# A change to a kernel

A Trainium2 kernel in raw Bass. Each change is traced through the code before it is run; then its result is given, and at the end why.

## The inputs

From the reference program:

~~~python
D_MODEL = 1024
BATCH = 1
SEQ = 256
DEPTH = 1
N_META = 16
EPS = 1e-6
MLA_HEADS = 8
Q_LORA = 384
KV_LORA = 256
QK_NOPE = 64
QK_ROPE = 32
V_DIM = 64
ROPE_BASE = 10000.0
Q_BLOCK = 128
LRU_WIDTH = D_MODEL
LRU_BLOCKS = 8
LRU_BW = LRU_WIDTH // LRU_BLOCKS
CONV_WIDTH = 4
LRU_C = 8.0
N_EXPERTS = 32
TOP_K = 4
D_FF = D_MODEL
SWIGLU_ALPHA = 1.702
SWIGLU_LIMIT = 7.0
EXPERT_BLOCK = 128
OFF_CQ = 0
OFF_CKV = OFF_CQ + Q_LORA
OFF_KR = OFF_CKV + KV_LORA
OFF_RX = OFF_KR + QK_ROPE
OFF_RG = OFF_RX + LRU_WIDTH
OFF_GATE = OFF_RG + LRU_WIDTH
D_IN = OFF_GATE + 2 * D_MODEL
kernel_name = 'hybrid_mla_rglru_moe_meta'
_drawn_inputs = setup_inputs
def setup_inputs(seed: int = 0) -> dict:
    key = jax.random.key(seed)
    ks = jax.random.split(key, 32)
    f32 = jnp.float32
    def nrm(k, shape, scale):
        return jax.random.normal(k, shape, f32) * scale
    def gain(k, shape):
        return 1.0 + 0.01 * jax.random.normal(k, shape, f32)
    L = DEPTH
    a0 = jax.random.uniform(ks[13], (L, LRU_WIDTH), f32, 0.9, 0.999)
    return {
        'x': nrm(ks[0], (BATCH, SEQ, D_MODEL), 1.0),
        'meta_tokens': nrm(ks[1], (N_META, D_MODEL), 1.0),
        'norm_mix_g': gain(ks[2], (L, D_MODEL)),
        'w_in': nrm(ks[3], (L, D_MODEL, D_IN), D_MODEL ** -0.5),
        'b_gate': nrm(ks[4], (L, 2 * D_MODEL), 0.02),
        'q_norm_g': gain(ks[5], (L, Q_LORA)),
        'w_uq': nrm(ks[6], (L, Q_LORA, MLA_HEADS * (QK_NOPE + QK_ROPE)), Q_LORA ** -0.5),
        'kv_norm_g': gain(ks[7], (L, KV_LORA)),
        'w_ukv': nrm(ks[8], (L, KV_LORA, MLA_HEADS * (QK_NOPE + V_DIM)), KV_LORA ** -0.5),
        'w_ao': nrm(ks[9], (L, MLA_HEADS * V_DIM, D_MODEL), (MLA_HEADS * V_DIM) ** -0.5),
        'conv_w': nrm(ks[10], (L, CONV_WIDTH, LRU_WIDTH), CONV_WIDTH ** -0.5),
        'conv_b': nrm(ks[11], (L, LRU_WIDTH), 0.02),
        'w_rg_a': nrm(ks[12], (L, LRU_BLOCKS, LRU_BW, LRU_BW), LRU_BW ** -0.5),
        'b_rg_a': nrm(ks[14], (L, LRU_WIDTH), 0.02),
        'w_rg_x': nrm(ks[15], (L, LRU_BLOCKS, LRU_BW, LRU_BW), LRU_BW ** -0.5),
        'b_rg_x': nrm(ks[16], (L, LRU_WIDTH), 0.02),
        'rg_lambda': jnp.log(a0) - jnp.log1p(-a0),
        'w_ro': nrm(ks[17], (L, LRU_WIDTH, D_MODEL), LRU_WIDTH ** -0.5),
        'w_out': nrm(ks[18], (L, D_MODEL, D_MODEL), D_MODEL ** -0.5),
        'norm_ffn_g': gain(ks[19], (L, D_MODEL)),
        'w_router': nrm(ks[20], (L, D_MODEL, N_EXPERTS), D_MODEL ** -0.5),
        'b_router': nrm(ks[21], (L, N_EXPERTS), 0.01),
        'w_up': nrm(ks[22], (L, N_EXPERTS, D_MODEL, 2 * D_FF), D_MODEL ** -0.5),
        'b_up': nrm(ks[23], (L, N_EXPERTS, 2 * D_FF), 0.02),
        'w_down': nrm(ks[24], (L, N_EXPERTS, D_FF, D_MODEL), D_FF ** -0.5),
        'b_down': nrm(ks[25], (L, N_EXPERTS, D_MODEL), 0.02),
        'norm_final_g': gain(ks[26], (D_MODEL,)),
    }
def setup_inputs(seed=0):
    import zlib
    import numpy as np
    out = dict(_drawn_inputs(seed))
    spreads = {}
    factors = {'b_gate': 3.245,
     'q_norm_g': 4.503,
     'kv_norm_g': 3.686,
     'b_rg_a': 33.802,
     'b_rg_x': 13.977,
     'b_up': 5.218,
     'b_down': 20.99,
     'norm_final_g': 176.431,
     'conv_b': 3.084,
     'norm_ffn_g': 3.097,
     'b_router': 4.33}
    for name, (base, spread) in spreads.items():
        noise = np.random.default_rng([zlib.crc32(name.encode()), seed]).standard_normal(out[name].shape)
        drawn = base * np.exp(spread * noise) if base else spread * noise
        out[name] = __import__('jax').numpy.asarray(drawn.astype(out[name].dtype))
    for name, factor in factors.items():
        out[name] = (out[name] * factor).astype(out[name].dtype)
    return out
~~~

## The kernel

This version passes the check below. Parts that the changes do not touch are left out, as marked.

~~~python
import math
from contextlib import ExitStack
import numpy as np
import concourse.bass as bass
from concourse import mybir
F32 = mybir.dt.float32
I32 = mybir.dt.int32
ALU = mybir.AluOpType
ACT = mybir.ActivationFunctionType
AX_X = mybir.AxisListType.X
P = 128
D = 1024
N_META = 16
SEQ = 256
T = SEQ + N_META
# ... lines 16 to 18 left out
NOPE, ROPE, VD = 64, 32, 64
QD = NOPE + ROPE
# ... lines 21 to 23 left out
E = 32
TOP_K = 4
F = 1024
# ... lines 27 to 33 left out
KT = D // P
QT = Q_LORA // P
KVT = KV_LORA // P
TT = SEQ // P
# ... lines 38 to 42 left out
CAP = 64
BLOCKS = SEQ // CAP
UNROLL = 4
GROUPS = E // UNROLL
PER_EXPERT = 12
NCOL = E * BLOCKS + UNROLL
# ... lines 49 to 56 left out
CA = {}
_n = 0
for _name, _w in (("ident", 128), ("ones", 128), ("mask", 272), ("rot", 32), ("cos", T), ("sin", T)):
# ... lines 60 to 62 left out
CB = {}
_n = 0
for _name, _w in (("upper", 128), ("slot_id", 128), ("pick", NCOL), ("block_base", NCOL)):
    CB[_name] = (_n, _n + _w)
    _n += _w
NCB = _n
def constants():
    a = np.zeros((P, NCA), np.float32)
    a[:, slice(*CA["ident"])] = np.eye(P, dtype=np.float32)
    a[:, slice(*CA["ones"])] = 1.0
    q, k = np.arange(P)[:, None], np.arange(P)[None, :]
    a[:, CA["mask"][0] + 144:CA["mask"][1]] = np.where(k <= q, 0.0, MASKED)
    half = ROPE // 2
    rot = np.zeros((ROPE, ROPE), np.float32)
# ... lines 77 to 79 left out
    a[NOPE:QD, slice(*CA["rot"])] = rot
    inv = (np.float32(ROPE_BASE) ** (-np.arange(0, ROPE, 2, dtype=np.float32) / np.float32(ROPE))).astype(np.float32)
    ang = np.arange(T, dtype=np.float32)[:, None] * inv[None, :]
    a[NOPE:QD, slice(*CA["cos"])] = np.tile(np.cos(ang).astype(np.float32).T, (2, 1))
    a[NOPE:QD, slice(*CA["sin"])] = np.tile(np.sin(ang).astype(np.float32).T, (2, 1))
    b = np.zeros((P, NCB), np.float32)
# ... lines 86 to 92 stand in the diff
    loads = [("in", 0, 256), ("in", 256, 256), ("in", 512, 160), ("in", OFF_RX, 256), ("in", OFF_RG, 256),
             ("uq", 0, 384), ("uq", 384, 384), ("ukv", 0, 1024), ("gates", 0, 2)]
    for p in range(1, 4):
        loads += [("in", OFF_RX + 256 * p, 256), ("in", OFF_RG + 256 * p, 256), ("gates", 2 * p, 2)]
    for p in range(5):
# ... lines 98 to 105 left out
def layer(nc, x_in, meta_in, vec_in, ca_in, cb_in, w_in, w_uq, w_ukv, w_ao, w_rg_a, w_rg_x, w_ro, w_out,
          norm_ffn_g, w_router, b_router, w_up, b_up, w_down, b_down, norm_final_g, out):
    with ExitStack() as ctx:
        def sb(name, shape, dt=F32):
            return ctx.enter_context(nc.sbuf_tensor(name, shape, dt))
        def sem(name):
            return ctx.enter_context(nc.semaphore(name))
        ring = sb("ring", [P, SLOTS, SLOT])
        X = sb("X", [P, TT, D])
# ... lines 115 to 119 left out
        ps = ctx.enter_context(nc.psum_tensor("ps", [P, 8, 512], F32))
        at = [0]
        def view(n, start=None):
            a = at[0] if start is None else start
            if start is None:
                at[0] += n
            assert a + n <= WORK, (a, n)
            return work[:, a:a + n]
        xnT = view(KT * T).rearrange("p (k t) -> p k t", k=KT)
        qh = view(HEADS * SEQ).rearrange("p (h t) -> p h t", h=HEADS)
# ... lines 130 to 132 left out
        cq = view(QT * SEQ).rearrange("p (k t) -> p k t", k=QT)
        ckv_at = at[0]
        ckv = view(KVT * T).rearrange("p (k t) -> p k t", k=KVT)
        oT = view(4 * SEQ).rearrange("p (k t) -> p k t", k=4)
# ... lines 137 to 143 left out
        xg = view(2 * SEQ).rearrange("p (k t) -> p k t", k=2)
        ug = view(2 * SEQ).rearrange("p (k t) -> p k t", k=2)
        gel_at = at[0]
        gel = view(KT * SEQ).rearrange("p (k t) -> p k t", k=KT)
        PT = view(2 * 384, cq_at).rearrange("p (b k q) -> p b k q", b=2, k=3)
        S = view(2 * T, ckv_at).rearrange("p (b t) -> p b t", b=2)
        xs = view(3 * D, rg_at).rearrange("p (k d) -> p k d", k=3)
        metab = view(D, rg_at + 3 * D)
        sqq = view(QT * SEQ, rg_at + 4 * D - 768).rearrange("p (k t) -> p k t", k=QT)
        sqk = view(KVT * T, cq_at + 1312).rearrange("p (k t) -> p k t", k=KVT)
        rq = view(SEQ, rg_at + 1100)
        rk = view(T, rg_at + 1100 + SEQ)
        ropeu = view(2 * SEQ, gel_at + 6 * SEQ).rearrange("p (k t) -> p k t", k=2)
        q_at = KT * T
        vec_rows = view(P, q_at)[0:NVEC, :]
        mT = view(KT * SEQ, rg_at).rearrange("p (k t) -> p k t", k=KT)
        ta = view(4 * SEQ, rg_at + 2 * (T + 3) + 10 * T).rearrange("p (k t) -> p k t", k=4)
        at[0] = 0
        xn2 = view(TT * D).rearrange("p (i d) -> p i d", i=TT)
        gfin = view(D)
        posm = view(TT * NCOL).rearrange("p (i n) -> p i n", i=TT)
        gate = view(TT * NCOL).rearrange("p (i n) -> p i n", i=TT)
        lg = view(TT * E).rearrange("p (i e) -> p i e", i=TT)
        selm = view(TT * E).rearrange("p (i e) -> p i e", i=TT)
        tmp = view(6 * E).rearrange("p (k e) -> p k e", k=6)
        assert at[0] <= q_at + HEADS * SEQ
        at[0] = q_at + HEADS * SEQ
        gffn = view(D)
# ... lines 172 to 186 stand in the diff
        act_h = view(512)
        actT = view(512).rearrange("p (j t) -> p j t", j=4)
        y = view(512)
        assert at[0] <= gel_at
        hT_at = gel_at
        hT = view(KT * SEQ, hT_at).rearrange("p (i k t) -> p i k t", i=TT, k=KT)
        sqx = xn2
        sqf = view(TT * D, hT_at).rearrange("p (i d) -> p i d", i=TT)
        flag_i = sb("flag_i", [1, 1], I32)
        ident = ca[:, slice(*CA["ident"])]
        ones = ca[:, slice(*CA["ones"])]
        maskc = ca[:, slice(*CA["mask"])]
        rotm = ca[NOPE:QD, slice(*CA["rot"])]
        cosT = ca[NOPE:QD, slice(*CA["cos"])]
        sinT = ca[NOPE:QD, slice(*CA["sin"])]
        upper = cb[:, slice(*CB["upper"])]
        slot_id = cb[:, slice(*CB["slot_id"])]
        pick_e = cb[:, slice(*CB["pick"])]
        block_base = cb[:, slice(*CB["block_base"])]
# ... lines 206 to 234 left out
        cmax = col(2)
# ... lines 236 to 238 left out
        slot_loaded = [sem(f"slot_loaded{s}") for s in range(SLOTS)]
        weights_used = sem("weights_used")
        const_in, ident_in, vec_in_s, x_in0, x_in1 = (
            sem(n) for n in ("const_in", "ident_in", "vec_in_s", "x_in0", "x_in1"))
        meta_in_s, moe_in, bdn_in, gfin_in = (
            sem(n) for n in ("meta_in_s", "moe_in", "bdn_in", "gfin_in"))
        dve_chain = sem("dve_chain")
        vecT_done, vec_read, vec_ready, softplus_in, sp_exp = (
            sem(n) for n in ("vecT_done", "vec_read", "vec_ready", "softplus_in", "sp_exp"))
        hc_ready, ssx_set, x0_sumsq, x0_var, x0_std = (
            sem(n) for n in ("hc_ready", "ssx_set", "x0_sumsq", "x0_var", "x0_std"))
        x0s_ready, x_sumsq, x_var, x_std, rsx_ready = (
            sem(n) for n in ("x0s_ready", "x_sumsq", "x_var", "x_std", "rsx_ready"))
        x1s_ready, ms_ready, xT_done, xT_read, xT_read_dve = (
            sem(n) for n in ("x1s_ready", "ms_ready", "xT_done", "xT_read", "xT_read_dve"))
        xs_read = sem("xs_read")
        proj_done, proj_read, lora_sq, lora_sum, lora_var = (
            sem(n) for n in ("proj_done", "proj_read", "lora_sq", "lora_sum", "lora_var"))
        lora_std, lora_ready, krot_done, qrot_done, rope_ready = (
            sem(n) for n in ("lora_std", "lora_ready", "krot_done", "qrot_done", "rope_ready"))
        scores_done, scores_read, rowmax_ready, exp_done, probs_ready = (
            sem(n) for n in ("scores_done", "scores_read", "rowmax_ready", "exp_done", "probs_ready"))
        probsT_done, probsT_ready, attn_done, attn_ready = (
            sem(n) for n in ("probsT_done", "probsT_ready", "attn_done", "attn_ready"))
        conv_ready, gelu_arg, gelu_tanh, gelu_free, lru_tanh = (
            sem(n) for n in ("conv_ready", "gelu_arg", "gelu_tanh", "gelu_free", "lru_tanh"))
        lru_arg, lru_sqrt, recurrence_done = (
            sem(n) for n in ("lru_arg", "lru_sqrt", "recurrence_done"))
        branch_done, branch_read, out_done, h_half, h_sumsq = (
            sem(n) for n in ("branch_done", "branch_read", "out_done", "h_half", "h_sumsq"))
        h_var, h_std, xn2_ready = (
            sem(n) for n in ("h_var", "h_std", "xn2_ready"))
        wr_ready, hT_done, hT_ready, hT_ready2, logits_done = (
            sem(n) for n in ("wr_ready", "hT_done", "hT_ready", "hT_ready2", "logits_done"))
        mask_ready, gexp_done, pos_done, pos_done_read, gate_ready = (
# ... lines 274 to 281 stand in the diff
            sem(n) for n in ("lin_ready", "act_ready", "actT_done", "actT_ready", "y_ready"))
        scat_done, scat_added = (
            sem(n) for n in ("scat_done", "scat_added"))
        last_scat, last_added, f_sumsq, f_var, f_std = (
            sem(n) for n in ("last_scat", "last_added", "f_sumsq", "f_var", "f_std"))
        fin_ready, out_stored = (
            sem(n) for n in ("fin_ready", "out_stored"))
# ... lines 289 to 304 left out
        hosts = hosts[2:] + [("gr", i) for i in range(KT)]
# ... lines 306 to 312 left out
        def _(spe):
            for k in range(3):
                src = x_in[0, P * k:P * k + P, :] if k < 2 else meta_in[:, :]
                if k < 2:
                    spe.dma_start(X[:, k, :], src).then_inc((x_in0, x_in1)[k], 16)
# ... lines 318 to 320 left out
            for n, (kind, a, w) in enumerate(LOADS):
# ... lines 322 to 324 left out
                if kind == "in":
                    parts = [(KT * w, kview[:, :, a:a + w], KT)]
                elif kind == "ro":
                    parts = [(KT * w, w_ro[0].rearrange("(k p) n -> p k n", p=P)[:, :, a:a + w], KT)]
# ... lines 329 to 344 left out
            def expert_loads(it, i):
                for u in range(UNROLL):
                    for c in range(PER_EXPERT):
                        m = u * PER_EXPERT + c
                        s = (M0 + m) % SLOTS
                        spe.wait_ge(weights_used, it * (UNROLL * PER_EXPERT) + (M0 + m - SLOTS + 1))
                        if c < KT:
                            src = w_up[0, i * UNROLL + u, P * c:P * c + P, :]
                            dst = ring[:, s, :]
                        else:
                            r = 2 * P * (c - KT)
                            src = w_down[0, i * UNROLL + u, r:r + 2 * P, :].rearrange("(k p) n -> p k n", p=P)
                            dst = ring[:, s, :].rearrange("p (k n) -> p k n", k=2)
                        spe.dma_start(dst, src).then_inc(slot_loaded[s], 16)
            with spe.Fori(0, GROUPS) as it:
                expert_loads(it, it)
# ... lines 361 to 366 left out
            for i in range(TT):
                spe.wait_ge(fin_ready, i + 1)
                spe.dma_start(out[0, P * i:P * i + P, :], X[:, i, :]).then_inc(out_stored, 16)
            spe.wait_ge(out_stored, 16 * TT)
        @block.gpsimd
        def _(pool):
            pool.wait_ge(attn_ready, NU)
            pool.dma_start(gffn, norm_ffn_g[0:1, :].broadcast_to([P, D])).then_inc(moe_in, 16)
# ... lines 375 to 381 stand in the diff
            pool.wait_ge(h_half, 2 * TT)
            pool.dma_start(gfin, norm_final_g.rearrange("(a d) -> a d", a=1).broadcast_to([P, D])).then_inc(gfin_in, 16)
        @block.tensor
        def _(pe):
# ... lines 386 to 410 left out
            def project(job, c, width, lo, hi, part=0, last=False):
# ... lines 412 to 414 left out
                wv = ring[:, slot_of(n), 0:KT * w].rearrange("p (k n) -> p k n", k=KT)
                for k in range(KT):
                    ins = nc.tensor.matmul(ps[part:part + width, b, 0:hi - lo], wv[:, k, o:o + width],
                                           xnT[:, k, lo:hi], start=(k == 0), stop=(k == KT - 1))
# ... lines 419 to 425 left out
            nc.tensor.transpose(ps[:, 7, 0:NVEC], vec_rows, ident[0:NVEC, 0:NVEC]).then_inc(vecT_done, 1)
            for t in range(3):
                pe.wait_ge((x0s_ready, x1s_ready, ms_ready)[t], 1)
                for i in range(KT):
                    c = slice(P * i, P * i + P)
                    if t == 0 and i == 7:
                        pe.wait_ge(vec_read, 1)
                    if t < 2:
                        nc.tensor.transpose(ps[:, i, N_META + P * t:N_META + P * t + P], xs[:, t, c], ident)
                    else:
                        nc.tensor.transpose(ps[:, i, 0:N_META], xs[0:N_META, 2, c], ident[0:N_META, 0:N_META])\
                          .then_inc(xT_done, 1)
            pe.wait_ge(xT_read, KT // 2)
            pe.wait_ge(xT_read_dve, KT // 2)
# ... lines 440 to 448 left out
            for k in range(QT):
                ins = nc.tensor.matmul(ps[:, 4, 0:SEQ], ones, sqq[:, k, :], start=(k == 0), stop=(k == QT - 1))
# ... lines 451 to 586 left out
            for g in range(2):
# ... lines 588 to 593 left out
                for i in range(4):
                    b = branch_begin()
                    for k in range(4):
                        ins = nc.tensor.matmul(ps[:, b, 0:SEQ], wv[:, k, P * i:P * i + P], oT[:, k, :],
# ... lines 598 to 602 left out
            def turn_h(i):
                for k in range(KT):
                    if k % 4 == 0:
                        pe.wait_ge(h_half, 2 * i + k // 4 + 1)
                    ins = nc.tensor.transpose(ps[:, 4 + 2 * i + k // 4, P * (k % 4):P * (k % 4) + P],
                                              X[:, i, P * k:P * k + P], ident)
                    if k % 4 == 3:
                        ins.then_inc(hT_done, 1)
            def router(i):
                pe.wait_ge(hT_ready, i + 1)
                for k in range(KT):
                    if k == 4:
                        pe.wait_ge(hT_ready2, i + 1)
                    ins = nc.tensor.matmul(ps[:, i, 0:E], hT[:, i, k, :], wr[:, k, :], start=(k == 0), stop=(k == KT - 1))
# ... lines 617 to 641 left out
            router(0)
            turn_h(1)
            router(1)
            pe.wait_ge(mask_ready, 1)
            nc.tensor.matmul(ps[:, 2, 0:E], upper, selm[:, 0, :], start=True, stop=True)
# ... lines 647 to 668 stand in the diff
                    ins = nc.tensor.matmul(ps[:, 6 + c, :], gpickT[CAP * c:CAP * c + CAP, (u + 1) % 2, i, :],
                                           y[CAP * c:CAP * c + CAP, :], start=True, stop=True)
# ... lines 671 to 686 stand in the diff
                    n = it * UNROLL + u
                    w0 = u * PER_EXPERT
                    def loaded(m):
                        s = (M0 + m) % SLOTS
# ... lines 691 to 728 stand in the diff
                        for k in range(2):
                            f = 2 * t + k
                            g, j = f // 4, f % 4
                            for c in range(2):
                                ins = nc.tensor.matmul(ps[CAP * c:CAP * c + CAP, 5, :], actT[:, j, CAP * g:CAP * g + CAP],
# ... lines 734 to 737 left out
            with pe.Fori(0, GROUPS) as it:
                experts(it)
            with pe.If(over > 0):
                with pe.Fori(1, BLOCKS) as j:
                    with pe.Fori(0, GROUPS) as i:
                        experts(j * GROUPS + i)
                pe.wait_ge(y_ready, BLOCKS * E + 1)
                pe.wait_ge(scat_added, TT * BLOCKS * E + 1)
            pe.wait_ge(y_ready, E + 1)
# ... lines 747 to 753 stand in the diff
            act.dma_start(vec_rows, vec_in[:, :]).then_inc(vec_in_s, 16)
            act.dma_start(ca[:, 0:P], ca_in[:, 0:P]).then_inc(ident_in, 16)
            act.dma_start(ca[:, P:], ca_in[:, P:]).then_inc(const_in, 16)
            act.wait_ge(ssx_set, 1)
            nc.scalar.activation(dummy, dummy, ACT.Sqrt)
            act.wait_ge(x_in0, 16)
            nc.scalar.activation(xs[:, 0, :], X[:, 0, :], ACT.Square, accum_out=ssx[:, 0:1]).then_inc(x0_sumsq, 1)
# ... lines 761 to 763 left out
            nc.scalar.activation(xs[:, 1, :], X[:, 1, :], ACT.Square, accum_out=ssx[:, 1:2]).then_inc(x_sumsq, 1)
# ... lines 765 to 772 left out
            nc.scalar.activation(xs[0:N_META, 2, :], metab[0:N_META, :], ACT.Copy, scale=rsx[0:N_META, 2:3])\
              .then_inc(ms_ready, 1)
            act.wait_ge(vec_ready, 1)
            for i in range(0, KT, 2):
                act.wait_ge(xT_done, i + 1)
                nc.scalar.activation(xnT[:, i, :], ps[:, i, 0:T], ACT.Copy, scale=v("norm_mix_g", i)).then_inc(xT_read, 1)
            act.wait_ge(softplus_in, 1)
            nc.scalar.activation(sp[:, 0:8], sp[:, 0:8], ACT.Exp, scale=-1.0).then_inc(sp_exp, 1)
            def read(job):
# ... lines 782 to 785 left out
                if kind == "cq":
                    ins = nc.scalar.activation(cq[:, i, :], ps[:, b, 0:SEQ], ACT.Copy)
                elif kind == "ckv":
                    ins = nc.scalar.activation(ckv[:, i, :], ps[:, b, 0:T], ACT.Copy)
                elif kind == "kr":
                    ins = nc.scalar.activation(kh[NOPE:QD, 0, :], ps[NOPE:QD, b, 0:T], ACT.Copy)
                elif kind == "rx":
# ... lines 793 to 796 left out
                    ins = nc.scalar.activation(rxp[:, i % 2, CONV - 1:], ps[:, b, 0:T], ACT.Copy)
                elif kind == "q":
                    ins = nc.scalar.activation(qh[0:QD, i, :], ps[0:QD, b, 0:SEQ], ACT.Copy)
                elif kind == "k":
                    nc.scalar.activation(kh[0:NOPE, 2 * i, :], ps[0:NOPE, b, 0:T], ACT.Copy)
                    ins = nc.scalar.activation(kh[0:NOPE, 2 * i + 1, :], ps[NOPE:P, b, 0:T], ACT.Copy)
                elif kind == "v":
                    m = min(P, T - P * i)
                    ins = nc.scalar.activation(vtok[0:m, i, :], ps[0:m, b, :], ACT.Copy)
                elif kind == "rg":
                    if i >= 2:
                        act.wait_ge(gelu_free, i // 2)
                    nc.scalar.activation(ug[:, i % 2, :], ps[:, b, 0:SEQ], ACT.Square)
                    ins = nc.scalar.activation(xg[:, i % 2, :], ps[:, b, 0:SEQ], ACT.Copy)
# ... lines 811 to 826 left out
            def attention_read(s):
                if 1 <= s <= NU:
# ... lines 829 to 832 left out
                    nc.scalar.activation(PT[:, r % 2, 0:full, :],
                                         ps[:, 6, 0:P * full].rearrange("p (k q) -> p k q", k=full), ACT.Copy)
                    t, m = kts[-1]
                    nc.scalar.activation(PT[0:m, r % 2, t, :], ps[0:m, 6, P * t:P * t + P], ACT.Copy)\
                      .then_inc(probsT_ready, 1)
                if s >= 2:
# ... lines 839 to 842 left out
                    nc.scalar.activation(oT[o:o + VD, h // 2, P * b:P * b + P], ps[o:o + VD, 6, 3 * P:4 * P], ACT.Copy)\
# ... lines 844 to 886 left out
            for i in range(TT):
                act.wait_ge(h_half, 2 * i + 2)
                if i == 0:
                    nc.scalar.activation(sqx[:, i, :], X[:, i, :], ACT.Square, accum_out=ss2[:, i:i + 1])\
                      .then_inc(h_sumsq, 1)
                act.wait_ge(hT_done, 2 * i + 1)
                nc.scalar.activation(hT[:, i, 0:4, :], ps[:, 4 + 2 * i, :].rearrange("p (k t) -> p k t", k=4),
                                     ACT.Copy).then_inc(hT_ready, 1)
                if i == 1:
                    nc.scalar.activation(sqx[:, i, :], X[:, i, :], ACT.Square, accum_out=ss2[:, i:i + 1])\
                      .then_inc(h_sumsq, 1)
                act.wait_ge(h_var, i + 1)
                nc.scalar.activation(rs2[:, i:i + 1], ss2[:, i:i + 1], ACT.Sqrt).then_inc(h_std, 1)
# ... lines 900 to 907 stand in the diff
            act.wait_ge(gpickT_done, 1)
            nc.scalar.activation(gpickT[:, 0, :, :], ps[:, 5, 0:SEQ].rearrange("p (i t) -> p i t", i=TT),
                                 ACT.Copy).then_inc(gpickT_ready, 1)
# ... lines 911 to 927 stand in the diff
                experts(it)
            act.wait_ge(flag_ready, 1)
            over = act.value_load(flag_i[0:1, 0:1], min_val=0, max_val=1)
            with act.If(over > 0):
# ... lines 932 to 935 left out
            for i in range(TT):
                for c in range(2):
                    act.wait_ge(last_added, 2 * i + c + 1)
                    nc.scalar.activation(sqf[:, i, 512 * c:512 * c + 512], X[:, i, 512 * c:512 * c + 512], ACT.Square,
# ... lines 940 to 943 left out
        def _(dve):
# ... lines 945 to 953 left out
            V.tensor_scalar(ssx[:, 0:1], ssx[:, 0:1], 1.0 / D, EPS, ALU.mult, ALU.add).then_inc(x0_var, 1)
# ... lines 955 to 958 left out
            V.tensor_scalar(xs[:, 0, :], X[:, 0, :], rsx[:, 0:1], None, ALU.mult).then_inc(x0s_ready, 1)
            dve.wait_ge(x_sumsq, 1)
            V.tensor_scalar(ssx[:, 1:2], ssx[:, 1:2], 1.0 / D, EPS, ALU.mult, ALU.add).then_inc(x_var, 1)
            dve.wait_ge(x_std, 1)
            link(V.reciprocal(rsx[:, 1:2], rsx[:, 1:2]))
            V.tensor_scalar(xs[:, 1, :], X[:, 1, :], rsx[:, 1:2], None, ALU.mult).then_inc(x1s_ready, 1)
            dve.wait_ge(x_sumsq, 2)
            V.tensor_scalar(ssx[:, 2:3], ssx[:, 2:3], 1.0 / D, EPS, ALU.mult, ALU.add).then_inc(x_var, 1)
# ... lines 967 to 973 left out
            for i in range(1, KT, 2):
# ... lines 975 to 979 left out
            link(V.tensor_scalar(sp[:, 16:24], sp[:, 0:8], 2.0, None, ALU.add))
# ... lines 981 to 983 left out
            link(V.tensor_scalar(sp[:, 24:32], sp[:, 0:8], 1.0 / 17, 1.0 / 15, ALU.mult, ALU.add))
            for d in (13, 11, 9, 7, 5, 3, 1):
                link(V.tensor_tensor(sp[:, 24:32], sp[:, 24:32], sp[:, 0:8], ALU.mult))
                link(V.tensor_scalar(sp[:, 24:32], sp[:, 24:32], 1.0 / d, None, ALU.add))
            link(V.tensor_tensor(sp[:, 24:32], sp[:, 24:32], sp[:, 16:24], ALU.mult))
            link(V.tensor_scalar(sp[:, 8:16], sp[:, 8:16], 0.0, None, ALU.max))
            link(V.scalar_tensor_tensor(out=sp[:, 24:32], in0=sp[:, 24:32], scalar=2.0, in1=sp[:, 8:16],
                                        op0=ALU.mult, op1=ALU.add))
# ... lines 992 to 994 left out
            dve.wait_ge(xT_done, KT)
# ... lines 996 to 1016 left out
            V.tensor_scalar(rq, ps[:, 4, 0:SEQ], 1.0 / Q_LORA, EPS, ALU.mult, ALU.add).then_inc(lora_var, 1)
            V.tensor_scalar(rk, ps[:, 5, 0:T], 1.0 / KV_LORA, EPS, ALU.mult, ALU.add).then_inc(lora_var, 1)
# ... lines 1019 to 1056 left out
            def gelu_end(p):
                dve.wait_ge(gelu_tanh, p + 1)
                V.scalar_tensor_tensor(out=gel[:, 2 * p:2 * p + 2, :], in0=ug, scalar=1.0, in1=xg,
                                       op0=ALU.add, op1=ALU.mult).then_inc(gelu_free, 1)
            def recur_arg(p):
# ... lines 1062 to 1064 left out
                V.scalar_tensor_tensor(out=th, in0=tr, scalar=1.0, in1=th, op0=ALU.add, op1=ALU.mult).then_inc(lru_arg, 1)
            def recur(p):
# ... lines 1067 to 1069 left out
                V.tensor_tensor_scan(tr[:, 0, :], av[:, 0, :], ti[:, 0, :], 0.0, ALU.mult, ALU.add)
                link(V.tensor_tensor_scan(tr[:, 1, :], av[:, 1, :], ti[:, 1, :], 0.0, ALU.mult, ALU.add))
# ... lines 1072 to 1074 left out
            def softmax_in(s):
# ... lines 1076 to 1081 left out
                ins = V.scalar_tensor_tensor(out=S[:, k, 0:w], in0=ps[:, 4 + k, 0:w], scalar=SCALE,
                                             in1=maskc[:, T - w:T], op0=ALU.mult, op1=ALU.add)
                ins.then_inc(scores_read, 1)
                dve.wait_ge(scores_read, s + 1)
                link(V.tensor_reduce(mx[:, k:k + 1], S[:, k, 0:w], AX_X, ALU.max))
# ... lines 1087 to 1098 left out
            def merge_rec(i):
                dve.wait_ge(proj_read, JOB[("gr", i)] + 1)
                dve.wait_ge(branch_done, i + 1)
                V.scalar_tensor_tensor(out=mT[:, i, :], in0=ta[:, i % 4, :], scalar=1.0, in1=ps[:, (3, 7)[i % 2], 0:SEQ],
                                       op0=ALU.add, op1=ALU.mult).then_inc(branch_read, 1)
            def merge_attn(i):
                dve.wait_ge(proj_read, JOB[("ga", i)] + 1)
                dve.wait_ge(branch_done, KT + i + 1)
                link(V.scalar_tensor_tensor(out=ta[:, i % 4, :], in0=ta[:, i % 4, :], scalar=1.0,
                                            in1=ps[:, (3, 7)[i % 2], 0:SEQ], op0=ALU.add, op1=ALU.mult))
                V.tensor_tensor(mT[:, i, :], mT[:, i, :], ta[:, i % 4, :], ALU.add).then_inc(branch_read, 1)
# ... lines 1110 to 1128 left out
                if kind == "gr" and i % 2 == 1 and i > 1:
                    merge_rec(i - 3)
                    merge_rec(i - 2)
            merge_rec(KT - 2)
            merge_rec(KT - 1)
# ... lines 1134 to 1147 stand in the diff
                dve.wait_ge(logits_done, i + 1)
                link(V.scalar_tensor_tensor(out=lg[:, i, :], in0=ps[:, i, 0:E], scalar=rs2[:, i:i + 1], in1=brt,
                                            op0=ALU.mult, op1=ALU.add))
                return V.max(t8[:, i, :], lg[:, i, :])
            def normed(i):
                V.scalar_tensor_tensor(out=xn2[:, i, :], in0=X[:, i, :], scalar=rs2[:, i:i + 1], in1=gffn,
                                       op0=ALU.mult, op1=ALU.mult).then_inc(xn2_ready, 1)
            for i in range(TT):
# ... lines 1156 to 1158 left out
                    dve.wait_ge(weights_used, M0)
                for c in range(2):
                    xi = X[:, i, 512 * c:512 * c + 512]
                    ins = V.scalar_tensor_tensor(out=xi, in0=ps[:, 2 * i + c, :], scalar=0.5, in1=xi,
                                                 op0=ALU.mult, op1=ALU.add)
# ... lines 1164 to 1170 stand in the diff
                    dve.wait_ge(h_sumsq, i + 1)
                    V.tensor_scalar(ss2[:, i:i + 1], ss2[:, i:i + 1], 1.0 / D, EPS, ALU.mult, ALU.add).then_inc(h_var, 1)
                dve.wait_ge(hT_done, 2 * i + 2)
                V.tensor_copy(hT[:, i, 4:8, :], ps[:, 5 + 2 * i, :].rearrange("p (k t) -> p k t", k=4))\
                 .then_inc(hT_ready2, 1)
                if i == 1:
                    logits(0)
                    dve.wait_ge(h_sumsq, i + 1)
                    V.tensor_scalar(ss2[:, i:i + 1], ss2[:, i:i + 1], 1.0 / D, EPS, ALU.mult, ALU.add).then_inc(h_var, 1)
# ... lines 1180 to 1186 left out
            k4 = t8[:, :, TOP_K - 1:TOP_K].broadcast_to([P, TT, E])
            gt, eq, rank = (tmp[:, 2 * q:2 * q + 2, :] for q in range(3))
            V.tensor_tensor(eq, lg, k4, ALU.is_equal)
            link(V.tensor_tensor(gt, lg, k4, ALU.is_gt))
            link(V.tensor_reduce(ngt, gt, AX_X, ALU.add))
            for i in range(TT):
                ins = V.tensor_tensor_scan(rank[:, i, :], ones[:, 0:E], eq[:, i, :], ngt[:, i:i + 1], ALU.mult, ALU.add)
            link(ins)
            link(V.scalar_tensor_tensor(out=eq, in0=rank, scalar=TOP_K + 0.5, in1=eq, op0=ALU.is_lt, op1=ALU.mult))
            V.tensor_tensor(selm, gt, eq, ALU.add).then_inc(mask_ready, 1)
            normed(1)
            dve.wait_ge(mask_ready, 1)
            dve.wait_ge(pos_done, 1)
            link(V.scalar_tensor_tensor(out=rank, in0=ps[:, 2, 0:TT * E].rearrange("p (i e) -> p i e", i=TT), scalar=1.0,
                                        in1=selm, op0=ALU.add, op1=ALU.mult))
            for j in range(BLOCKS + 1):
                w = min(E, NCOL - E * j)
                bb = block_base[:, E * j:E * j + w].rearrange("p (a n) -> p a n", a=1).broadcast_to([P, TT, w])
                ins = V.scalar_tensor_tensor(out=posm[:, :, E * j:E * j + w], in0=rank[:, :, 0:w], scalar=-1.0,
                                             in1=bb, op0=ALU.add, op1=ALU.subtract)
                if j == 0:
                    link(ins)
                    pick_tokens(0)
            dve.wait_ge(gexp_done, TT)
            link(V.tensor_tensor(lg, lg, selm, ALU.mult))
            link(V.tensor_reduce(esum, lg, AX_X, ALU.add))
            link(V.reciprocal(esum, esum))
            for i in range(TT):
                for j in range(BLOCKS + 1):
                    w = min(E, NCOL - E * j)
                    ins = V.tensor_scalar(gate[:, i, E * j:E * j + w], lg[:, i, 0:w], esum[:, i:i + 1], None, ALU.mult)
            ins.then_inc(gate_ready, 1)
# ... lines 1219 to 1253 stand in the diff
            over = dve.value_load(flag_i[0:1, 0:1], min_val=0, max_val=1)
            with dve.If(over > 0):
                with dve.Fori(1, BLOCKS) as j:
                    with dve.Fori(0, GROUPS) as i:
                        experts(j * GROUPS + i)
# ... lines 1259 to 1265 stand in the diff
                V.tensor_scalar(ssf[:, i:i + 1], ssf[:, i:i + 1], 1.0 / D, EPS, ALU.mult, ALU.add).then_inc(f_var, 1)
            def final_norm(i):
                dve.wait_ge(f_std, i + 1)
                link(V.reciprocal(rsf[:, i:i + 1], rsf[:, i:i + 1]))
                V.scalar_tensor_tensor(out=X[:, i, :], in0=X[:, i, :], scalar=rsf[:, i:i + 1], in1=gfin,
# ... lines 1271 to 1280 left out
_INS = ["x", "meta_tokens", "vec", "ca", "cb", "w_in", "w_uq", "w_ukv", "w_ao", "w_rg_a", "w_rg_x", "w_ro", "w_out",
        "norm_ffn_g", "w_router", "b_router", "w_up", "b_up", "w_down", "b_down", "norm_final_g"]
def kernel(**inputs):
    import concourse.bacc as _bacc
    from concourse.bass_utils import run_bass_kernel_spmd as _run
    arrays = {k: np.ascontiguousarray(np.asarray(a)) for k, a in inputs.items()}
    arrays["vec"] = np.concatenate([arrays[name].reshape(rows, P) for name, rows in VEC_ROWS], axis=0)
# ... lines 1288 to 1294 left out
    args.append(nc.dram_tensor("out_0_dram", (1, SEQ, D), F32, kind="ExternalOutput").ap())
# ... lines 1296 to 1298 left out
~~~

## The check

Each version is built for the chip and then run in the instruction-level simulator with its race detector on. The run must end, and the outputs must be finite and agree with the reference within bounds. A version can fail by a data race, a semaphore race, a deadlock, NaN or inf, wrong values, a read of memory that it has not written, or a refusal by the build. The simulator fills memory that was never written with NaN and refuses most reads of bytes that still belong to an earlier tile. The race detector takes semaphore waits and drains, with what follows from them, as order. Queue order serves between TensorE's matmuls and transposes, except in the row-tile case below; on another engine it does not order a compute instruction's write after an earlier compute instruction's read, whatever the distance. It also counts as data races, when nothing orders them, two engines on one PSUM bank and 32-partition quadrant, reads included; two matmuls from different row tiles of one tiling mode into one bank and quadrant; and two Pool instructions in which different Q7 cores both read or both write the same 16 partitions, the cores being counted from each operand's start partition. A wait on an engine's compute instruction covers its earlier compute instructions. Most reads of SBUF or PSUM bytes last written under another tensor's name are refused, padding included.

## Change 1, to the kernel above

~~~diff
--- before.py
+++ after.py
@@ -86,7 +86,7 @@
     b[:, slice(*CB["upper"])] = np.triu(np.ones((P, P), np.float32), 1)
     b[:, slice(*CB["slot_id"])] = np.arange(P) % CAP
     n = np.arange(NCOL)
-    b[:E, slice(*CB["pick"])] = (n[None, :] % E == np.arange(E)[:, None])
+    b[:2 * E, slice(*CB["pick"])] = (n[None, :] % E == np.arange(2 * E)[:, None] % E)
     b[:, slice(*CB["block_base"])] = CAP * (n // E)
     return a, b
 def mixer_loads():
@@ -172,15 +172,14 @@
         wr = view(KT * E).rearrange("p (k e) -> p k e", k=KT)
         brt = view(E)
         cb = view(NCB)
-        bup = view(2 * F)
+        bup = view(F)
+        xeT = view(2 * KT * P).rearrange("p (b k t) -> p b k t", b=2, k=KT)
         assert at[0] <= ckv_at + KVT * T
         at[0] = ckv_at + KVT * T
         sel = view(2 * CAP).rearrange("p (b t) -> p b t", b=2)
-        pick = view(TT * CAP).rearrange("p (i t) -> p i t", i=TT)
+        pick = view(TT * P).rearrange("p (i u t) -> p i u t", i=TT, u=2)
         gpick = view(TT * P).rearrange("p (i t) -> p i t", i=TT)
         gpickT = view(2 * TT * P).rearrange("p (b i t) -> p b i t", b=2, i=TT)
-        xe = view(512)
-        xeT = view(512).rearrange("p (j t) -> p j t", j=4)
         hg = view(512)
         hl = view(512)
         sg = view(512)
@@ -274,8 +273,8 @@
             sem(n) for n in ("mask_ready", "gexp_done", "pos_done", "pos_done_read", "gate_ready"))
         gateT_done, flag_ready, pick_ready, route_ready = (
             sem(n) for n in ("gateT_done", "flag_ready", "pick_ready", "route_ready"))
-        y_zeroed, gather_done, xe_ready, xeT_done, xeT_ready = (
-            sem(n) for n in ("y_zeroed", "gather_done", "xe_ready", "xeT_done", "xeT_ready"))
+        y_zeroed, gather_done, xeT_ready = (
+            sem(n) for n in ("y_zeroed", "gather_done", "xeT_ready"))
         gpickT_done, gpickT_ready, hidden_read, glu_ready, sig_done = (
             sem(n) for n in ("gpickT_done", "gpickT_ready", "hidden_read", "glu_ready", "sig_done"))
         lin_ready, act_ready, actT_done, actT_ready, y_ready = (
@@ -375,7 +374,8 @@
             pool.dma_start(wr, w_router[0].rearrange("(k p) e -> p k e", p=P)).then_inc(moe_in, 16)
             pool.dma_start(brt, b_router[0:1, :].broadcast_to([P, E])).then_inc(moe_in, 16)
             pool.dma_start(cb, cb_in[:, :]).then_inc(moe_in, 16)
-            pool.dma_start(bup[0:E, :], b_up[0]).then_inc(moe_in, 16)
+            for b in range(2):
+                pool.dma_start(bup[E * b:E * b + E, :], b_up[0, :, F * b:F * b + F]).then_inc(moe_in, 16)
             pool.wait_ge(y_zeroed, 1)
             for c in range(2):
                 pool.dma_start(y[CAP * c:CAP * c + E, :], b_down[0, :, 512 * c:512 * c + 512]).then_inc(bdn_in, 16)
@@ -647,22 +647,23 @@
             nc.tensor.matmul(ps[:, 2, E:2 * E], ones, selm[:, 0, :], start=True, stop=False, skip_group_check=True)
             nc.tensor.matmul(ps[:, 2, E:2 * E], upper, selm[:, 1, :], start=False, stop=True, skip_group_check=True)\
               .then_inc(pos_done, 1)
-            nc.tensor.matmul(ps[:, 3, 0:E], ones, selm[:, 0, :], start=True, stop=False)
-            nc.tensor.matmul(ps[:, 3, 0:E], ones, selm[:, 1, :], start=False, stop=True).then_inc(pos_done, 1)
-            def gather():
-                for c in range(2):
+            nc.tensor.matmul(ps[:, 1, 64:64 + E], ones, selm[:, 0, :], start=True, stop=False)
+            nc.tensor.matmul(ps[:, 1, 64:64 + E], ones, selm[:, 1, :], start=False, stop=True).then_inc(pos_done, 1)
+            def gather(h):
+                for j in range(4):
                     for i in range(TT):
-                        ins = nc.tensor.matmul(ps[CAP * c:CAP * c + CAP, 2, :], pick[:, i, :],
-                                               xn2[:, i, 512 * c:512 * c + 512], start=(i == 0), stop=(i == TT - 1))
+                        ins = nc.tensor.matmul(ps[:, 2 + h, P * j:P * j + P], xn2[:, i, P * (4 * h + j):P * (4 * h + j) + P],
+                                               pick[:, i, :, :], start=(i == 0), stop=(i == TT - 1))
                 ins.then_inc(gather_done, 1)
-            def turn_route():
+            def turn_route(bank, o):
                 for i in range(TT):
-                    ins = nc.tensor.transpose(ps[:, 5, P * i:P * i + P], gpick[:, i, :], ident)
+                    ins = nc.tensor.transpose(ps[:, bank, o + P * i:o + P * i + P], gpick[:, i, :], ident)
                 ins.then_inc(gpickT_done, 1)
-            def turn_gathered():
-                for j in range(4):
-                    ins = nc.tensor.transpose(ps[:, 3, P * j:P * j + P], xe[:, P * j:P * j + P], ident)
-                ins.then_inc(xeT_done, 1)
+            def up_bias(par):
+                for q in range(4):
+                    c, b = q % 2, q // 2
+                    nc.tensor.matmul(ps[CAP * c:CAP * c + CAP, b, :], sel[E * b:E * b + E, par, :],
+                                     bup[E * b:E * b + E, 512 * c:512 * c + 512], start=True, stop=False)
             def scatter(u, i, it):
                 pe.wait_ge(scat_added, (it * UNROLL + u) * TT + (i + 1))
                 for c in range(2):
@@ -671,16 +672,16 @@
                 ins.then_inc(scat_done, 1)
             pe.wait_ge(xn2_ready, TT)
             pe.wait_ge(pick_ready, 1)
-            gather()
+            gather(0)
+            gather(1)
             pe.wait_ge(gate_ready, 1)
             for i in range(TT):
                 ins = nc.tensor.transpose(ps[:, 4, P * i:P * i + P], gate[:, i, 0:P], ident)
             ins.then_inc(gateT_done, 1)
-            pe.wait_ge(xe_ready, 1)
+            pe.wait_ge(route_ready, 1)
+            turn_route(5, 0)
             pe.wait_ge(pos_done_read, 1)
-            turn_gathered()
-            pe.wait_ge(route_ready, 1)
-            turn_route()
+            up_bias(0)
             pe.wait_ge(bdn_in, 32)
             def experts(it):
                 for u in range(UNROLL):
@@ -691,38 +692,33 @@
                         before = sum(32 if LOADS[q][0] == "gates" else 16 for q in range(s, M0, SLOTS))
                         pe.wait_ge(slot_loaded[s], it * (16 * UNROLL * PER_EXPERT // SLOTS) + (before + 16 * (m // SLOTS + 1)))
                         return s
-                    pe.wait_ge(hidden_read, n + 1)
-                    for q in range(4):
-                        c, b = q % 2, q // 2
-                        nc.tensor.matmul(ps[CAP * c:CAP * c + CAP, b, :], sel[0:E, u % 2, :],
-                                         bup[0:E, 512 * q:512 * q + 512], start=True, stop=False)
-                    pe.wait_ge(xeT_ready, n + 1)
                     for k in range(KT):
+                        if u % 2 == 0 and k % 4 == 0:
+                            pe.wait_ge(xeT_ready, n + (k // 4 + 1))
                         s = loaded(w0 + k)
-                        g, j = k // 4, k % 4
                         for q in range(4):
                             c, b = q % 2, q // 2
-                            ins = nc.tensor.matmul(ps[CAP * c:CAP * c + CAP, b, :], xeT[:, j, CAP * g:CAP * g + CAP],
+                            ins = nc.tensor.matmul(ps[CAP * c:CAP * c + CAP, b, :], xeT[:, u // 2, k, CAP * (u % 2):CAP * (u % 2) + CAP],
                                                    ring[:, s, 512 * q:512 * q + 512], start=False, stop=(k == KT - 1))
                         ins.then_inc(weights_used, 1)
                         if k == 1:
                             pe.wait_ge(y_ready, n + 1)
                             scatter(u, 0, it)
-                        if k == 4:
-                            scatter(u, 1, it)
+                    if u % 2 == 0:
+                        pe.wait_ge(pick_ready, it * (UNROLL // 2) + (u // 2 + 2))
+                    pe.wait_ge(gpickT_ready, n + 1)
+                    gather(u % 2)
                     pe.wait_ge(route_ready, n + 2)
-                    pe.wait_ge(xe_ready, n + 1)
-                    gather()
-                    pe.wait_ge(gpickT_ready, n + 1)
-                    turn_route()
+                    pe.wait_ge(hidden_read, n + 1)
+                    up_bias((u + 1) % 2)
                     pe.wait_ge(act_ready, n + 1)
                     for j in range(4):
                         ins = nc.tensor.transpose(ps[:, 4, P * j:P * j + P], act_h[:, P * j:P * j + P], ident)
                     ins.then_inc(actT_done, 1)
-                    pe.wait_ge(xe_ready, n + 2)
-                    turn_gathered()
+                    scatter(u, 1, it)
+                    pe.wait_ge(xeT_ready, n + 2)
+                    turn_route(3 - u % 2, 0)
                     pe.wait_ge(actT_ready, n + 1)
-                    pe.wait_ge(gpickT_ready, n + 2)
                     for t in range(4):
                         s = loaded(w0 + KT + t)
                         wv = ring[:, s, :].rearrange("p (k n) -> p k n", k=2)
@@ -747,7 +743,7 @@
             pe.wait_ge(scat_added, TT * E + 1)
             for i in range(TT):
                 for c in range(2):
-                    nc.tensor.matmul(ps[:, (6 if i == 0 else 0) + c, :], gpickT[CAP * c:CAP * c + CAP, 1, i, :],
+                    nc.tensor.matmul(ps[:, (6 if i == 0 else 4) + c, :], gpickT[CAP * c:CAP * c + CAP, 1, i, :],
                                      y[CAP * c:CAP * c + CAP, :], start=True, stop=True).then_inc(last_scat, 1)
         @block.scalar
         def _(act):
@@ -900,8 +896,10 @@
             act.wait_ge(mask_ready, 1)
             for i in range(TT):
                 nc.scalar.activation(lg[:, i, :], lg[:, i, :], ACT.Exp, bias=nm1[:, i:i + 1]).then_inc(gexp_done, 1)
-            act.wait_ge(gather_done, 1)
-            nc.scalar.activation(xe, ps[:, 2, :], ACT.Copy).then_inc(xe_ready, 1)
+            for h in range(2):
+                act.wait_ge(gather_done, h + 1)
+                nc.scalar.activation(xeT[:, 0, 4 * h:4 * h + 4, :], ps[:, 2 + h, :].rearrange("p (j t) -> p j t", j=4),
+                                     ACT.Copy).then_inc(xeT_ready, 1)
             act.wait_ge(gateT_done, 1)
             nc.scalar.activation(gpickT[:, 1, :, :], ps[:, 4, 0:SEQ].rearrange("p (i t) -> p i t", i=TT),
                                  ACT.Copy).then_inc(y_ready, 1)
@@ -911,17 +909,19 @@
             def experts(it):
                 for u in range(UNROLL):
                     n = it * UNROLL + u
+                    h = u % 2
                     act.wait_ge(glu_ready, n + 1)
                     nc.scalar.activation(sg, hg, ACT.Sigmoid, scale=ALPHA).then_inc(sig_done, 1)
-                    act.wait_ge(gather_done, n + 2)
-                    act.wait_ge(xeT_done, n + 1)
-                    nc.scalar.activation(xe, ps[:, 2, :], ACT.Copy).then_inc(xe_ready, 1)
-                    act.wait_ge(gpickT_done, n + 2)
-                    nc.scalar.activation(gpickT[:, (u + 1) % 2, :, :], ps[:, 5, 0:SEQ].rearrange("p (i t) -> p i t", i=TT),
-                                         ACT.Copy).then_inc(gpickT_ready, 1)
+                    act.wait_ge(gather_done, n + 3)
+                    nc.scalar.activation(xeT[:, 1 - u // 2, 4 * h:4 * h + 4, :],
+                                         ps[:, 2 + h, :].rearrange("p (j t) -> p j t", j=4), ACT.Copy).then_inc(xeT_ready, 1)
                     act.wait_ge(actT_done, n + 1)
                     nc.scalar.activation(actT, ps[:, 4, :].rearrange("p (j t) -> p j t", j=4), ACT.Copy)\
                       .then_inc(actT_ready, 1)
+                    act.wait_ge(gpickT_done, n + 2)
+                    nc.scalar.activation(gpickT[:, (u + 1) % 2, :, :],
+                                         ps[:, 3 - h, 0:SEQ].rearrange("p (i t) -> p i t", i=TT),
+                                         ACT.Copy).then_inc(gpickT_ready, 1)
                     act.wait_ge(weights_used, n * PER_EXPERT + (M0 + PER_EXPERT))
                     nc.scalar.activation(y, ps[:, 5, :], ACT.Copy).then_inc(y_ready, 1)
             with act.Fori(0, GROUPS) as it:
@@ -1134,14 +1134,14 @@
             for i in range(KT):
                 merge_attn(i)
             def pick_tokens(n):
-                for i in range(TT):
-                    ins = V.tensor_scalar(pick[:, i, :], slot_id[:, 0:CAP], posm[:, i, bass.ds(n, 1)], None, ALU.is_equal)
-                ins.then_inc(pick_ready, 1)
+                at_slot = slot_id.rearrange("p (i u t) -> p i u t", i=1, u=2).broadcast_to([P, TT, 2, CAP])
+                wanted = posm[:, :, bass.ds(n, 2)].rearrange("p i (u t) -> p i u t", t=1).broadcast_to([P, TT, 2, CAP])
+                V.tensor_tensor(pick, at_slot, wanted, ALU.is_equal).then_inc(pick_ready, 1)
             def route(n, par):
                 for i in range(TT):
                     V.tensor_scalar(gpick[:, i, :], slot_id, posm[:, i, bass.ds(n, 1)], gate[:, i, bass.ds(n, 1)],
                                     ALU.is_equal, ALU.mult)
-                V.tensor_scalar(sel[0:E, par, :], ones[0:E, 0:CAP], pick_e[0:E, bass.ds(n, 1)], None, ALU.mult)\
+                V.tensor_scalar(sel[0:2 * E, par, :], ones[0:2 * E, 0:CAP], pick_e[0:2 * E, bass.ds(n, 1)], None, ALU.mult)\
                  .then_inc(route_ready, 1)
             t8 = top8.rearrange("p (i k) -> p i k", i=TT)
             def logits(i):
@@ -1164,7 +1164,7 @@
                     ins.then_inc(h_half, 1)
                 if i == 0:
                     V.memset(y, 0.0).then_inc(y_zeroed, 1)
-                    dve.wait_ge(moe_in, 16 * 5)
+                    dve.wait_ge(moe_in, 16 * 6)
                     g8 = vec[:, VEC_AT["norm_ffn_g"]:VEC_AT["norm_ffn_g"] + KT].rearrange("p (k a) -> p k a", a=1)
                     V.tensor_tensor(wr, wr, g8.broadcast_to([P, KT, E]), ALU.mult).then_inc(wr_ready, 1)
                 if i == 0:
@@ -1219,35 +1219,34 @@
             dve.wait_ge(gate_ready, 1)
             route(0, 0)
             dve.wait_ge(pos_done, 2)
-            V.tensor_reduce(cmax[:, 0:1], ps[:, 3, 0:E], AX_X, ALU.max).then_inc(pos_done_read, 1)
+            V.tensor_reduce(cmax[:, 0:1], ps[:, 1, 64:64 + E], AX_X, ALU.max).then_inc(pos_done_read, 1)
             dve.wait_ge(pos_done_read, 1)
             link(V.tensor_scalar(cmax[:, 1:2], cmax[:, 0:1], CAP + 0.5, None, ALU.is_gt))
             V.tensor_copy(flag_i[0:1, 0:1], cmax[0:1, 1:2]).then_inc(flag_ready, 1)
-            dve.sem_inc(hidden_read, 1)
             dve.sem_inc(scat_added, 1)
-            dve.wait_ge(xeT_done, 1)
-            V.tensor_copy(xeT, ps[:, 3, :].rearrange("p (j t) -> p j t", j=4)).then_inc(xeT_ready, 1)
+            def add_scattered(n, i):
+                dve.wait_ge(scat_done, n * TT + (i + 1))
+                xi = X[:, i, :].rearrange("p (c n) -> p c n", c=2)
+                V.tensor_tensor(xi, ps[:, 6:8, :], xi, ALU.add).then_inc(scat_added, 1)
             def experts(it):
                 for u in range(UNROLL):
                     n = it * UNROLL + u
+                    if u % 2 == 0:
+                        dve.wait_ge(gather_done, n + 2)
+                        pick_tokens(n + 2)
                     dve.wait_ge(gpickT_done, n + 1)
-                    pick_tokens(n + 1)
                     route(n + 1, (u + 1) % 2)
-                    for i in range(TT):
-                        dve.wait_ge(scat_done, n * TT + (i + 1))
-                        xi = X[:, i, :].rearrange("p (c n) -> p c n", c=2)
-                        V.tensor_tensor(xi, ps[:, 6:8, :], xi, ALU.add).then_inc(scat_added, 1)
+                    add_scattered(n, 0)
                     dve.wait_ge(weights_used, n * PER_EXPERT + (M0 + KT))
                     V.tensor_scalar(hg, ps[:, 0, :], LIMIT, None, ALU.min).then_inc(glu_ready, 1)
                     V.tensor_scalar(hl, ps[:, 1, :], LIMIT, -LIMIT, ALU.min, ALU.max).then_inc(hidden_read, 1)
-                    dve.wait_ge(hidden_read, n + 2)
+                    dve.wait_ge(hidden_read, n + 1)
                     V.scalar_tensor_tensor(out=hl, in0=hl, scalar=1.0, in1=hg, op0=ALU.add, op1=ALU.mult)\
                      .then_inc(lin_ready, 1)
                     dve.wait_ge(lin_ready, n + 1)
                     dve.wait_ge(sig_done, n + 1)
                     V.tensor_tensor(act_h, hl, sg, ALU.mult).then_inc(act_ready, 1)
-                    dve.wait_ge(xeT_done, n + 2)
-                    V.tensor_copy(xeT, ps[:, 3, :].rearrange("p (j t) -> p j t", j=4)).then_inc(xeT_ready, 1)
+                    add_scattered(n, 1)
             with dve.Fori(0, GROUPS) as it:
                 experts(it)
             dve.wait_ge(flag_ready, 1)
@@ -1259,7 +1258,7 @@
             def add_last(i, c):
                 dve.wait_ge(last_scat, 2 * i + c + 1)
                 xi = X[:, i, 512 * c:512 * c + 512]
-                V.tensor_tensor(xi, ps[:, (6 if i == 0 else 0) + c, :], xi, ALU.add).then_inc(last_added, 1)
+                V.tensor_tensor(xi, ps[:, (6 if i == 0 else 4) + c, :], xi, ALU.add).then_inc(last_added, 1)
             def final_var(i):
                 dve.wait_ge(f_sumsq, 2 * i + 2)
                 link(V.tensor_tensor(ssf[:, i:i + 1], ssh[:, 2 * i:2 * i + 1], ssh[:, 2 * i + 1:2 * i + 2], ALU.add))
~~~

### Trace

1. Hunks in order.
- `pick` constant: rows 0..63, pattern repeated mod E.
- `bup` shrinks to F; `xeT` becomes 2048 words, two buffers; `pick` doubles; `xe` goes.
- `xe_ready`, `xeT_done` removed.
- Pool: two `bup` DMAs into partitions 0..31 and 32..63; `moe_in` gains 16.
- PE: count matmuls move to bank 1; `gather(h)` writes bank 2+h; `turn_route(bank, o)`; new `up_bias` on banks 0, 1.
- PE prologue: two gathers, `turn_route(5, 0)`, `up_bias(0)`.
- PE loop reordered; `scatter(u, 1)` moves later; the `gpickT_ready >= n + 2` wait is removed.
- Last scatter for i=1 goes to banks 4, 5.
- ACT: copies from banks 2+h into `xeT`, from 3-h into `gpickT`.
- DVE: paired `pick_tokens`, `sel` on 64 partitions, `16 * 6`, `cmax` from bank 1, initial `hidden_read` increment removed, `add_scattered`, `add_last` banks.

2. Space. Region before `ckv_at + KVT*T`: q_at = 2176, `qh` ends at 4224, where `gffn` starts. New total: 1024+256+32+520+1024+2048 = 4904; old: 3880, with NCB = 128+128+132+132 = 520. The lines sizing the buffers between `qh` and `cq` are left out, so the assert cannot be formed. The second region changes by +128 −1024 words and shrinks. All views share the name `work`.

3. `moe_in`: gffn, wr, brt, cb and two `bup` DMAs make six; `16 * 6` = 96 needs all of them.

4. `up_bias` row tiles. Do q=0,1 (`sel[0:32]`, row 0) and q=2,3 (`sel[32:64]`, row 32) meet in a bank? b=0 writes bank 0, b=1 writes bank 1: different banks. Against neighbours in the same 32-row, 64-column shape: the next `up_bias` writes the same banks from the same rows. The up matmuls that follow use 128 rows, another tiling mode. `sel` and `bup` start on the same partition. Values: `bup[32+e]` holds `b_up[e, 1024:2048]`, and column 512c gives the old 512q for q=2,3. Accumulation: c=0 and c=1 occupy separate quadrants, so their `start=True` flags do not disturb each other.

5. Bank 1 in the prologue. Count matmuls write `ps[:, 1, 64:96]` after `mask_ready >= 1`; `logits(1)` reads bank 1 on DVE before the `selm` instruction that raises `mask_ready`, and a wait on a compute instruction covers the earlier compute instructions of that engine. `up_bias(0)` follows `pe.wait_ge(pos_done_read, 1)`, the `cmax` read, and `route_ready >= 1` covers `sel[:, 0]`.

6. Banks 2, 3 in the prologue. The `rank` read of bank 2 precedes `pick_tokens(0)`, and PE waits `pick_ready >= 1`. `gather` runs four groups in sequence in one bank; the Trainium skill's "PSUM — Partial Sum Buffer" states that a first matmul clears bits, not data, so finished columns survive. Output is [d, 2×64 slots], matching `xeT[..., CAP*(u%2)]`.

7. Counts. `gather_done`: 2 in the prologue, n+3 after expert n; ACT waits n+3. `xeT_ready` likewise reaches n+3. Even n waits n+1, n+2: halves gathered in experts n−2 (value n+1) and n−1 (n+2). `pick_ready`: pick(n+2) gives n/2+2; PE waits `it*2 + u//2 + 2`: n=0 →2, n=2 →3, n=4 →4, n=30 →17. `hidden_read` is n+1 after `hl` of expert n; both waits use n+1. Last overflow pick: n=126, columns 128, 129 < 132.

8. `pick` overwrite. pick(n+2) follows `gather_done >= n+2`, the second gather of the earlier pair. Odd-n gather reuses the same `pick`, and the next overwrite needs n+3 counted from that odd n. Closed.

9. `xeT` buffers. In u=0,1 ACT writes buffer 1, in u=2,3 buffer 0. The write follows `gather_done >= n+3`, later on PE than all readers of that buffer two experts earlier. Readers in expert n use `u // 2`, the other buffer. The prologue fills buffer 0.

10. Banks 2, 3 in the loop. `gather(u%2)` at n writes bank 2+h. Expert n−1 has the other parity, so its `turn_route` bank 3−(1−h) = 2+h; its copy raises `gpickT_ready` to n+1, which PE awaits. For n=0, value 1 comes from the prologue `gpickT[:, 0]` copy, later on ACT than both `xeT` copies. `turn_route(3−h)` at n writes the bank gathered in n−1, whose copy gave `xeT_ready` = n+2, awaited just above. ACT reads bank 2+h and 3−h on one engine, while PE writes the other only under these waits.

11. Bank 5, losing `gpickT_ready >= n+2`. For n=0 the prologue copy from bank 5 is covered by `gpickT_ready >= 1`. The `y` copy of n−1 is covered by `y_ready >= n+1` at k=1. `y` overwrite follows `weights_used` of the down matmuls, which come after `scatter(u, 1)` on PE.

12. `gpickT[(u+1)%2]`. `scatter(u, 1)` reads it, ACT overwrites after `gpickT_done >= n+2`, raised by `turn_route`, which is queued after that scatter. The buffer scatter n reads was written in expert n−2 (value n), covered by the wait for n in expert n−1. `gpick` is rewritten after `gpickT_done >= n+1` and read after `route_ready >= n+2`. `sel[(u+1)%2]` was last read by `up_bias` in n−2, before `turn_route` of n−1.

13. Scatter counts. `scat_added` starts at 1; scatter(n,0) waits 2n+1, given by `add_scattered(n−1, 1)`; scatter(n,1) waits 2n+2, from `add_scattered(n, 0)`. No cycle: DVE route(n+1) needs `turn_route` of n−1; add(n,0) needs k=1; `hg` needs k=7; add(n,1) follows `act_ready`, which PE awaits before scatter(n,1). ACT order sigmoid, `xeT`, `actT`, `gpickT`, `y` matches PE order gather, transposes, `turn_route`, down.

14. Other reuse. Bank 4 transposes at n follow `actT_ready >= n` in n−1; at n=0 `y_ready >= 1` covers the gate copy. `hg` rewritten at n+1 after DVE's `sig_done` and `lin_ready` waits. `hl` at n+1 versus the `act_h` read of it: DVE waits `scat_done` from scatter(n,1), behind PE's `act_ready` wait. `act_h` rewrite follows `scat_done`, later than the transposes.

15. Final scatter. Banks 6, 7 for i=0 and 4, 5 for i=1: each row tile has its own bank. `y_ready >= E+1` = 33 covers the last bank 5 read and the earlier bank 4 read on ACT. The trailing `up_bias` leaves banks 0, 1 with an unfinished group that nothing printed reads. DVE adds to banks 6 while PE writes 7, 4, 5: different banks.

16. `pick_tokens` operands. Two SBUF inputs from partition 0, four dimensions, with a register offset and broadcast on `wanted`; on this form the Trainium skill does not say. `posm` columns 0, 1 are written in the linked j=0 instruction. The new `xeT` bytes alias mixer buffers, first written after `gather_done`, long behind `h_half`.

17. No certain fault was found. Open points are the unformed space assert of step 2 and the dynamic broadcast operand of step 16. The riskiest new access is `turn_route(3 - u % 2, 0)` into a bank ACT has just read, closed by `pe.wait_ge(xeT_ready, n + 2)`. The version is expected to pass.

Verdict before the run: it passes the check (chance of passing: 69 in 100).

### Result

The version passed the check. It also gave the right result on a Trainium2 chip.

## Why change 1 passed

A near version failed with a data race:

~~~text
PsumBankConflict: PSUM bank conflict (core 0): Activation READ(ps) and the earlier PE WRITE(ps) both use PSUM bank 4, partitions 0-31, and nothing orders them: the earlier instruction is PE instruction #682 and engine Activation is only synchronized with PE instructions through #680.
Prior Instruction I-1900 :  PE Matmult out=[dt.float32@ps_set+2432:[[4096, 128], [1, 128]]] in=[dt.float32@ca_set:[[1104, 128], [1, 128]], dt.float32@work_set+9760:[[16800, 128], [1, 128]]] start_tensor_calc=True stop_tensor_calc=True is_transpose=True tile_size=(128, 128) tile_position=(0, 0)  update:S[gpickT_done]++1
[cut]
~~~

From that version to this one:

~~~diff
--- before.py
+++ after.py
@@ -680,5 +680,5 @@
             ins.then_inc(gateT_done, 1)
             pe.wait_ge(route_ready, 1)
-            turn_route(4, SEQ)
+            turn_route(5, 0)
             pe.wait_ge(pos_done_read, 1)
             up_bias(0)
@@ -744,5 +744,5 @@
             for i in range(TT):
                 for c in range(2):
-                    nc.tensor.matmul(ps[:, (6 if i == 0 else 0) + c, :], gpickT[CAP * c:CAP * c + CAP, 1, i, :],
+                    nc.tensor.matmul(ps[:, (6 if i == 0 else 4) + c, :], gpickT[CAP * c:CAP * c + CAP, 1, i, :],
                                      y[CAP * c:CAP * c + CAP, :], start=True, stop=True).then_inc(last_scat, 1)
         @block.scalar
@@ -905,5 +905,5 @@
                                  ACT.Copy).then_inc(y_ready, 1)
             act.wait_ge(gpickT_done, 1)
-            nc.scalar.activation(gpickT[:, 0, :, :], ps[:, 4, SEQ:2 * SEQ].rearrange("p (i t) -> p i t", i=TT),
+            nc.scalar.activation(gpickT[:, 0, :, :], ps[:, 5, 0:SEQ].rearrange("p (i t) -> p i t", i=TT),
                                  ACT.Copy).then_inc(gpickT_ready, 1)
             def experts(it):
@@ -1259,5 +1259,5 @@
                 dve.wait_ge(last_scat, 2 * i + c + 1)
                 xi = X[:, i, 512 * c:512 * c + 512]
-                V.tensor_tensor(xi, ps[:, (6 if i == 0 else 0) + c, :], xi, ALU.add).then_inc(last_added, 1)
+                V.tensor_tensor(xi, ps[:, (6 if i == 0 else 4) + c, :], xi, ALU.add).then_inc(last_added, 1)
             def final_var(i):
                 dve.wait_ge(f_sumsq, 2 * i + 2)
~~~

The tightest place is the prologue. ScalarE copies the gate transposes out of `ps[:, 4, 0:SEQ]` after only `act.wait_ge(gateT_done, 1)`, while TensorE goes on to `turn_route` without waiting for that copy. The rule, given by the message and by the Trainium skill's "PSUM — Partial Sum Buffer" alike: two engines unordered on one bank and quadrant collide; that page adds that disjoint columns do not help.

The near version called `turn_route(4, SEQ)`. I-1900 writes at offset 2432 = 4·512 + 256 + 128: bank 4, column `SEQ + P`, the i=1 transpose that raises `gpickT_done`. It is #682, and ScalarE was synchronized only through #680, which fits the last gate transpose. The read is the gate copy, since ScalarE's later copies from bank 4 come after its wait for `gpickT_done`.

`turn_route(5, 0)` puts those writes in another bank, where the original kernel also had them. The diff's other change, the last scatter's move from banks 0 and 1 to 4 and 5, has no part in this message. Bank 5 is closed on both sides: its VectorE reader `ps[:, 5 + 2 * i, :]` (i=0) lies behind `pe.wait_ge(hT_ready2, i + 1)`, the copy out waits `gpickT_done >= 1`, and the first down matmuls follow `pe.wait_ge(gpickT_ready, n + 1)`.

In the loop, banks 2 and 3 alternate under that same wait and `pe.wait_ge(xeT_ready, n + 2)`. The near version on a chip: not run.

The trace in hindsight. The forecast was right. Steps 10, 11 and 13 carried it: bank reuse in the loop and the semaphore counts recount correctly.

Step 9 is false in "all readers of that buffer two experts earlier": for even n the buffer is read by experts n−2 and n−1, for odd n by n−3 and n−2. All precede the gather on TensorE, so the conclusion stands. Step 15's "DVE adds to banks 6" is misworded: VectorE reads bank 6 and adds into `X`; the banks are still different.

No step tested the prologue's `turn_route(5, 0)` against the unordered gate copy from bank 4, the place where the near version broke; step 11 covered only later reuse of bank 5.

Step 2 rested on left-out lines, step 16 on an undocumented operand form. The pass and the chip run settle both for these inputs.

To carry over. When a change reassigns PSUM banks, check each TensorE write against every copy that another engine may still be making from that bank, in the prologue as well as the loop. Disjoint columns of one bank and quadrant do not separate them; a different bank or a semaphore wait does.
